# A change to a kernel

A Trainium2 kernel in Tile. Each change is traced through the code before it is run; then its result is given, and at the end why.

## The inputs

From the reference program:

~~~python
D_MODEL = 1024
BATCH = 1
SEQ = 512
DEPTH = 1
HG_HEADS = 8
HG_HEAD_DIM = 128
HG_WIDTH = HG_HEADS * HG_HEAD_DIM
HG_CHUNK = 64
LRU_WIDTH = D_MODEL
LRU_HEADS = 8
LRU_HEAD_DIM = LRU_WIDTH // LRU_HEADS
LRU_CONV = 4
LRU_C = 8.0
CONV_WIDTH = D_MODEL
CONV_KERNEL = 31
N_BRANCH = 3
D_FF = 2816
MIX_COLS = (4 * HG_WIDTH) + (2 * LRU_WIDTH) + (2 * CONV_WIDTH) + (N_BRANCH * D_MODEL)
kernel_name = "hybrid_hgrn2_rglru_conformer_macaron"
_first_inputs = setup_inputs
_narrow_inputs = setup_inputs
~~~

The reference program's inputs, by name, type and shape:

~~~text
x: float32 [1, 512, 1024]
norm_ffn1: float32 [1, 1024]
ffn1_w_in: float32 [1, 1024, 5632]
ffn1_w_out: float32 [1, 2816, 1024]
norm_mix: float32 [1, 1024]
w_in_mix: float32 [1, 1024, 11264]
b_in_mix: float32 [1, 11264]
hgrn_lb_logits: float32 [1, 1024]
hg_norm: float32 [1, 128]
lru_conv_w: float32 [1, 4, 1024]
lru_conv_b: float32 [1, 1024]
lru_gate_w: float32 [1, 2, 8, 128, 128]
lru_gate_b: float32 [1, 2, 1024]
lru_lambda: float32 [1, 1024]
cv_dw_w: float32 [1, 31, 1024]
cv_dw_b: float32 [1, 1024]
cv_ln_g: float32 [1, 1024]
cv_ln_b: float32 [1, 1024]
w_branch: float32 [1, 3, 1024, 1024]
w_out_mix: float32 [1, 1024, 1024]
norm_ffn2: float32 [1, 1024]
ffn2_w_in: float32 [1, 1024, 5632]
ffn2_w_out: float32 [1, 2816, 1024]
norm_final: float32 [1024]
~~~

## The kernel

This version passes the check below. Parts that the changes do not touch are left out, as marked.

~~~python
from collections import deque
from contextlib import ExitStack
from types import SimpleNamespace
import numpy as np
import concourse.bacc as bacc
import concourse.bass as bass
import concourse.tile as tile
from concourse import mybir
from concourse.bass_utils import run_bass_kernel_spmd
F32 = mybir.dt.float32
F32R = mybir.dt.float32r
U8 = mybir.dt.uint8
AF = mybir.ActivationFunctionType
ALU = mybir.AluOpType
P = 128
S = 512
D = 1024
KT = D // P
DFF = 2816
FT = DFF // P
NTOK = S // P
HEADS = 8
CONVK = 31
LRUK = 4
EPS = 1e-6
LN_EPS = 1e-5
LEVELS = [1, 2, 4, 8, 16]
SMALL = {}
_off = 0
for _n, _w in [("nf1", 8), ("nmx", 8), ("nf2", 8), ("bin", 88), ("lb", 8), ("hgn", 1),
               ("lcw", 32), ("lcb", 8), ("lgb", 16), ("lam", 8), ("cvw", 31 * 8), ("cvb", 8),
               ("lng", 8), ("lnb", 8)]:
    SMALL[_n] = (_off, _w)
    _off += _w
NSMALL = _off
MIX = {n: 8 * i for i, n in enumerate(["hq", "hf", "hi", "hg", "lx", "lg", "ca", "cb", "ga", "gb", "gc"])}
def mixer_order():
    order = []
    for i in range(8):
        order += [("m", MIX["ca"] + i), ("m", MIX["cb"] + i)]
    for i in range(8):
        order += [("m", MIX[n] + i) for n in ("lx", "lg", "hq", "hf", "hi", "hg")]
    for g, b in (("gb", "b1"), ("ga", "b0"), ("gc", "b2")):
        order += [("m", MIX[g] + n) for n in range(8)]
        order += [(b, n) for n in range(8)]
    order += [("o", n) for n in range(8)]
    return order
MIXER = mixer_order()
def _cols(w, n0):
    k = w.shape[0] // P
    return w[:, n0 * P:(n0 + 1) * P].reshape(k, P, P)
def pack_weights(f1i, f1o, wmx, wbr, wom, f2i, f2o):
    parts = []
    def ffn_in(wi, first):
        group = [_cols(wi, n) for j in range(first) for n in (j, FT + j)]
        if group:
            parts.append(np.stack(group, axis=1).reshape(-1, P, P))
        for j in range(first, FT):
            parts.append(_cols(wi, j))
            parts.append(_cols(wi, FT + j))
    ffn_in(f1i, 2)
    for n in range(KT):
        parts.append(_cols(f1o, n))
    for kind, n in MIXER:
        if kind == "m":
            parts.append(_cols(wmx, n))
        elif kind == "o":
            parts.append(_cols(wom, n))
        else:
            parts.append(_cols(wbr[int(kind[1])], n))
    ffn_in(f2i, 0)
    for half in range(2):
        parts.append(np.stack([_cols(f2o, n) for n in range(4 * half, 4 * half + 4)], axis=1).reshape(-1, P, P))
    w = np.concatenate(parts, axis=0)
    nb = w.shape[0]
    assert nb % 16 == 0
    w = w.reshape(nb // 16, 16, P, P).transpose(0, 2, 1, 3)
    return np.ascontiguousarray(w).reshape(nb // 16, P, 16 * P)
def pack_small(i):
    out = np.zeros((P, NSMALL), np.float32)
    def put(name, a):
        o, w = SMALL[name]
        out[:, o:o + w] = a
    col = lambda v: v.reshape(-1, P).T
    put("nf1", col(i["norm_ffn1"][0]))
    put("nmx", col(i["norm_mix"][0]))
    put("nf2", col(i["norm_ffn2"][0]))
    put("bin", col(i["b_in_mix"][0]))
    put("lb", col(i["hgrn_lb_logits"][0]))
    put("hgn", col(i["hg_norm"][0]))
    put("lcw", col(i["lru_conv_w"][0].reshape(-1)))
    put("lcb", col(i["lru_conv_b"][0]))
    put("lgb", col(i["lru_gate_b"][0].reshape(-1)))
    put("lam", col(i["lru_lambda"][0]))
    put("cvw", col(i["cv_dw_w"][0].reshape(-1)))
    put("cvb", col(i["cv_dw_b"][0]))
    put("lng", col(i["cv_ln_g"][0]))
    put("lnb", col(i["cv_ln_b"][0]))
    return out
def level_masks():
    m = np.zeros((P, len(LEVELS), 2, 64), np.float32)
    s = np.arange(P)
    for li, b in enumerate(LEVELS):
        for half in range(2):
            for j in range(P // (2 * b)):
                m[:, li, half, j * b:(j + 1) * b] = ((s // (2 * b) == j) & (s % (2 * b) // b == half))[:, None]
    return m.reshape(P, len(LEVELS) * P)
def view(a, off, *dims):
    return bass.AP(tensor=a.tensor, offset=a.offset + off, ap=[list(a.ap[0])] + [list(d) for d in dims])
class Kernel:
    NPAGES = 81
    CHUNK = 16
    UNIT = 8
    RBUFS = 2
    WBUFS = 4
    AHEAD = 2
    WPRIO = 20
    FPRIO = 200
    FILL = (4, 2, 5, 5)
    LGROUP = 4
    HGROUP = 2
    TAIL = (3, 7)
    WARM = 10
    MARK = 3
    def __init__(self, ctx, tc, d):
        self.tc, self.nc, self.d = tc, tc.nc, d
        self.const = ctx.enter_context(tc.tile_pool(name="const", bufs=1))
        self.ring = ctx.enter_context(tc.tile_pool(name="ring", bufs=1))
        self.pgs = ctx.enter_context(tc.tile_pool(name="pgs", bufs=1))
        self.tiny = ctx.enter_context(tc.tile_pool(name="tiny", bufs=2))
        self.ps = ctx.enter_context(tc.tile_pool(name="ps", bufs=4, space=bass.MemoryType.PSUM))
        self.free_pages = deque(range(self.NPAGES))
        self.uid = 0
        self.filler = deque()
        self.tails = deque()
        self.n_blocks = d["w"].shape[0] * self.CHUNK
        self.units = {}
        self.raws = {}
        self.next_unit = 0
        self.next_raw = 0
        self.blk = 0
    def name(self, s):
        self.uid += 1
        return f"{s}{self.uid}"
    def page(self, dt=F32, what="pg"):
        i = self.free_pages.popleft()
        t = self.pgs.tile([P, S], dt, tag=f"pg{i}", name=self.name(what))
        return (i, t)
    def drop(self, *pages):
        for p in pages:
            self.free_pages.append(p[0])
    def acc(self):
        return self.ps.tile([P, S], F32, tag="acc", name=self.name("acc"))
    def aux(self):
        return self.ps.tile([P, S], F32, tag="aux", name=self.name("aux"))
    def tn(self, w, what, bufs=2):
        return self.tiny.tile([P, w], F32, tag=what, name=self.name(what), bufs=bufs)
    def sm(self, name, i=0, w=1):
        o = SMALL[name][0] + i
        return self.small[:, o:o + w]
    def fetch(self):
        c = self.next_raw
        if c * self.CHUNK >= self.n_blocks:
            return
        raw = self.ring.tile([P, self.CHUNK, P], F32, tag="raw", name=f"raw{c}", bufs=self.RBUFS)
        self.nc.sync.dma_start(out=raw, in_=self.d["w"][c].rearrange("p (b n) -> p b n", n=P))
        self.raws[c] = raw
        self.next_raw += 1
    def fetch_part(self, i, blocks):
        c, o = divmod(i * blocks, self.CHUNK)
        if o == 0:
            self.raws[c] = self.ring.tile([P, self.CHUNK, P], F32, tag="raw", name=f"raw{c}", bufs=self.RBUFS)
            self.next_raw = c + 1
        self.nc.sync.dma_start(out=self.raws[c][:, o:o + blocks, :],
                               in_=self.d["w"][c, :, o * P:(o + blocks) * P].rearrange("p (b n) -> p b n", n=P))
    def split_unit(self):
        with self.tc.high_priority(offset=self.WPRIO):
            self._split_unit()
    def _split_unit(self):
# ... lines 180 to 188 left out
        raw = self.raws[c][:, o:o + self.UNIT, :]
        hi = self.ring.tile([P, self.UNIT, P], F32R, tag="whi", name=f"whi{u}", bufs=self.WBUFS)
        lo = self.ring.tile([P, self.UNIT, P], F32R, tag="wlo", name=f"wlo{u}", bufs=self.WBUFS)
        step = self.UNIT // 2 if u < 2 else self.UNIT
        for a in range(0, self.UNIT, step):
            z = slice(a, a + step)
            i = nc.scalar.activation(out=hi[:, z, :], in_=raw[:, z, :], func=AF.Copy)
            if u == self.MARK:
                self.mark = i
            self.last_lo = nc.vector.tensor_tensor(out=lo[:, z, :], in0=raw[:, z, :], in1=hi[:, z, :].bitcast(F32),
                                                   op=ALU.subtract)
        self.units[u] = (hi, lo)
# ... lines 201 to 204 left out
    def wblock(self):
        u, o = divmod(self.blk, self.UNIT)
        while self.next_unit <= min(u + self.AHEAD, self.n_blocks // self.UNIT - 1):
            self.split_unit()
        self.blk += 1
        self.units.pop(u - 1, None)
        hi, lo = self.units[u]
        return hi[:, o, :], lo[:, o, :]
    def gemm(self, ops, out):
        nc = self.nc
        n = len(ops)
        for k, (xh, xl) in enumerate(ops):
            hi, lo = self.wblock()
            nc.tensor.matmul(out, lhsT=hi, rhs=xh[1], start=(k == 0), stop=False)
            nc.tensor.matmul(out, lhsT=hi, rhs=xl[1], start=False, stop=False)
            self.last_mm = nc.tensor.matmul(out, lhsT=lo, rhs=xh[1], start=False, stop=(k == n - 1))
    def gemm_group(self, ops, outs):
        nc = self.nc
        n = len(ops)
        for k, (xh, xl) in enumerate(ops):
            for out in outs:
                hi, lo = self.wblock()
                nc.tensor.matmul(out, lhsT=hi, rhs=xh[1], start=(k == 0), stop=False)
                nc.tensor.matmul(out, lhsT=hi, rhs=xl[1], start=False, stop=False)
                self.last_mm = nc.tensor.matmul(out, lhsT=lo, rhs=xh[1], start=False, stop=(k == n - 1))
    def behind(self, *ins):
        st = ExitStack()
        for i in ins:
            st.enter_context(self.tc.issue_after(getattr(i, "ins", i)))
        return st
    def wrow(self):
        u, o = divmod(self.blk, self.UNIT)
        self.wblock()
        self.blk += 3
        hi, lo = self.units[u]
        flat = lambda t: t[:, o:o + 4, :].rearrange("p b n -> p (b n)")
        return flat(hi), flat(lo)
    def run_filler(self, k):
        tc = self.tc
        at = tc.cur_priority
        tc.cur_priority = at + self.FPRIO
        with self.behind(self.last_lo):
            while k > 0 and self.filler:
                self.filler.popleft()()
                k -= 1
        tc.cur_priority = at
    def split(self, src, func=None):
        nc = self.nc
        hi = self.page(F32R, "hi")
        lo = self.page(F32R, "lo")
        nc.scalar.activation(out=hi[1], in_=src, func=AF.Copy)
        nc.vector.tensor_tensor(out=lo[1], in0=src, in1=hi[1].bitcast(F32), op=ALU.subtract)
        return hi, lo
    def split_scaled(self, src, g):
        nc = self.nc
        hi = self.page(F32R, "hi")
        lo = self.page(F32R, "lo")
        nc.scalar.activation(out=hi[1], in_=src, func=AF.Identity, scale=g)
        nc.vector.scalar_tensor_tensor(out=lo[1], in0=src, scalar=g, in1=hi[1].bitcast(F32),
                                       op0=ALU.mult, op1=ALU.subtract)
        return hi, lo
    def sq_start(self):
        self.sqacc = None
    def sq_add(self, src):
        nc = self.nc
        sq = self.page(F32, "sq")
        nc.scalar.activation(out=sq[1], in_=src, func=AF.Square)
        if self.sqacc is None:
            self.sqacc = sq
        else:
            nc.vector.tensor_tensor(out=self.sqacc[1], in0=self.sqacc[1], in1=sq[1], op=ALU.add)
            self.drop(sq)
    def rstd_tok(self, ps_col, n, eps, w=NTOK, what="rst"):
        nc = self.nc
        v = self.tn(w, "var")
        r = self.tn(w, what)
        nc.vector.tensor_scalar(out=v, in0=ps_col, scalar1=1.0 / n, scalar2=eps, op0=ALU.mult, op1=ALU.add)
        nc.gpsimd.tensor_tensor(out=r, in0=v, in1=self.mhalf[:, :w], op=ALU.pow)
        return r
    def tok_sums(self, src):
        nc = self.nc
        ps = self.aux()
        for t in range(NTOK):
            nc.tensor.matmul(ps[:, t:t + 1], lhsT=src[:, t * P:(t + 1) * P], rhs=self.ones[:, 0:1],
                             start=True, stop=True)
        return ps[:, :NTOK]
    def tok_bcast(self, col):
        nc = self.nc
        parts = self.tiny.tile([P, 2, NTOK], F32R, tag="cs", name=self.name("cs"), bufs=2)
# ... lines 294 to 301 left out
        ps = self.aux()
        with self.behind(self.last_mm):
            for i, dg in enumerate(pages):
                nc.tensor.matmul(ps, lhsT=self.ones_r, rhs=dg[1], start=(i == 0), stop=(i == 1))
# ... lines 306 to 309 left out
    def stats(self):
        sums = self.tok_sums(self.sqacc[1])
        self.rtok = self.rstd_tok(sums, D, EPS, what="rln")
        self.drop(self.sqacc)
        self.sqacc = None
    def spread_sums(self, parts):
        ps = self.aux()
        with self.behind(self.last_mm):
            for i, p in enumerate(parts):
                self.nc.tensor.matmul(ps, lhsT=self.ones_r, rhs=p[1], start=(i == 0), stop=(i == 1))
        self.drop(*parts)
        return ps
    def load(self):
        nc, d = self.nc, self.d
        self.small = self.const.tile([P, NSMALL], F32, name="small")
        self.ident = self.const.tile([P, P], F32, name="ident")
        self.ones = self.const.tile([P, P], F32, name="ones")
        self.mhalf = self.const.tile([P, 8], F32, name="mhalf")
        self.masks = self.const.tile([P, len(LEVELS), 256], U8, name="masks")
        nc.gpsimd.memset(self.ones, 1.0)
        nc.gpsimd.memset(self.mhalf, -0.5)
        self.ones_r = self.const.tile([P, P], F32R, name="ones_r")
        nc.scalar.activation(out=self.ones_r, in_=self.ones, func=AF.Copy)
        warm = self.const.tile([P, 1], F32, name="warm")
        nc.scalar.activation(out=warm, in_=self.mhalf[:, 0:1], func=AF.Sigmoid)
        ps = self.aux()
        for _ in range(self.WARM):
            nc.tensor.matmul(ps[:, :P], lhsT=self.ones, rhs=self.ones, start=True, stop=True)
        self.x = []
        for k in range(KT):
            self.x.append(self.page(F32, "x"))
        nc.scalar.dma_start(out=self.small[:, :8], in_=d["small"][:, :8])
        for k in range(KT):
            nc.sync.dma_start(out=self.x[k][1], in_=d["x"][:, k, :])
            self.fetch_part(k, 4)
        nc.sync.dma_start(out=self.small[:, 8:], in_=d["small"][:, 8:])
        nc.sync.dma_start(out=self.ident, in_=d["ident"])
        self.mask_src = [self.page(F32, "mk") for _ in range(2)]
        nc.sync.dma_start(out=self.mask_src[0][1], in_=d["masks"][:, :S])
        nc.sync.dma_start(out=self.mask_src[1][1][:, :P], in_=d["masks"][:, S:])
    def prepare(self):
        nc = self.nc
        t = lambda n: self.const.tile([P, 8], F32, name=n)
        lb, oml = t("lb"), t("oml")
        m, e, s = t("lb_m"), t("lb_e"), t("lb_s")
        l = self.sm("lb", 0, 8)
        tt, ts = nc.vector.tensor_tensor, nc.vector.tensor_scalar
        nc.vector.tensor_copy(out=m, in_=l)
# ... lines 358 to 365 left out
        self.lb, self.oml = lb, oml
        for li in range(len(LEVELS)):
            mk = self.mask_src[li // 4][1]
            nc.vector.tensor_copy(
                out=self.masks[:, li, :].rearrange("p (c r n) -> p c r n", c=2, r=2),
                in_=view(mk, li % 4 * P, [64, 2], [0, 2], [1, 64]))
        self.drop(*self.mask_src)
        lam = self.sm("lam", 0, 8)
        a, u, u2, pz, base = t("sp_a"), t("sp_u"), t("sp_u2"), t("sp_p"), t("sp_b")
        nc.gpsimd.memset(base, float(np.e))
# ... lines 376 to 393 left out
        self.nbf = t("nbf")
        ts(out=self.nbf, in0=self.sm("bin", MIX["hf"], 8), scalar1=-1.0, scalar2=None, op0=ALU.mult)
    def enter_raw(self, gain):
        self.op = []
        for k in range(KT):
            self.op.append(self.split_scaled(self.x[k][1], self.sm(gain, k)))
    def enter_stats(self):
        self.sq_start()
        for k in range(KT):
            self.sq_add(self.x[k][1])
    def ffn_in(self, first):
# ... lines 405 to 409 left out
        if first:
            early = [self.acc(), self.acc(), self.aux(), self.aux()]
            self.gemm_group(self.op, early)
            with self.behind(self.mark):
                self.enter_stats()
            self.stats()
        ready = deque(early[i:i + 2] for i in range(0, len(early), 2))
        for j in range(FT):
            if rstd is None or not ready:
                pg = self.acc()
                self.gemm(self.op, pg)
# ... lines 421 to 442 left out
    def ffn_out(self, h, rstd, next_gain):
# ... lines 444 to 450 left out
        for n in range(KT):
# ... lines 452 to 456 left out
            self.drop(t)
            self.op.append(self.split_scaled(self.x[n][1], self.sm(next_gain, n)))
            self.sq_add(self.x[n][1])
        for o in h:
# ... lines 461 to 478 left out
    def last(self, h):
        nc = self.nc
        tt, ts = nc.vector.tensor_tensor, nc.vector.tensor_scalar
        stt = nc.vector.scalar_tensor_tensor
        gain = [self.page(F32, "gain") for _ in range(2)]
        for g in range(2):
            nc.sync.dma_start(out=gain[g][1], in_=self.d["nfin"][:, g * S:(g + 1) * S].to_broadcast([P, S]))
        rh = self.const.tile([P, NTOK], F32, name="rh")
        ts(out=rh, in0=self.rtok, scalar1=0.5, scalar2=None, op0=ALU.mult)
        def mm(ps, k, t, hi, lo):
            xh, xl = h[k]
            a, b = xh[1][:, t * P:(t + 1) * P], xl[1][:, t * P:(t + 1) * P]
            nc.tensor.matmul(ps, lhsT=a, rhs=hi, start=(k == 0), stop=False)
            nc.tensor.matmul(ps, lhsT=a, rhs=lo, start=False, stop=False)
            nc.tensor.matmul(ps, lhsT=b, rhs=hi, start=False, stop=(k == FT - 1))
        def evac(ps, t, g, z, total):
            x, w = self.xt[t][g][1][:, z], gain[g][1][:, z]
            stt(out=x, in0=ps[:, z], scalar=rh[:, t:t + 1], in1=x, op0=ALU.mult, op1=ALU.add)
            junk, s1 = self.page(F32, "junk"), self.tn(1, "s1", 4)
            nc.scalar.activation(out=junk[1][:, z], in_=x, func=AF.Square, accum_out=s1)
            self.drop(junk)
            tt(out=x, in0=x, in1=w, op=ALU.mult)
            v = self.tn(1, "sv", 6)
            if total is None:
                ts(out=v, in0=s1, scalar1=1.0 / D, scalar2=EPS, op0=ALU.mult, op1=ALU.add)
            else:
                stt(out=v, in0=s1, scalar=1.0 / D, in1=total, op0=ALU.mult, op1=ALU.add)
            return v
        ps = [self.acc() for _ in range(NTOK)]
# ... lines 508 to 521 left out
        for t, z, p in parts:
# ... lines 523 to 530 left out
            for g in range(2):
                x = self.xt[t][g][1]
                if g == 0:
                    nc.scalar.activation(out=x, in_=x, func=AF.Copy, scale=r)
                else:
                    ts(out=x, in0=x, scalar1=r, scalar2=None, op0=ALU.mult)
                eng = nc.scalar if g == 0 else nc.sync
                eng.dma_start(out=self.d["y"][t * P:(t + 1) * P, g * S:(g + 1) * S], in_=x)
    def conv_glu(self, i, pa, pb, rstd):
        nc = self.nc
        b_a, b_b = self.sm("bin", MIX["ca"] + i), self.sm("bin", MIX["cb"] + i)
        sg, cu = self.page(F32, "sg"), self.page(F32, "cu")
        if rstd is not None:
            za, zb = self.page(F32, "za"), self.page(F32, "zb")
            nc.vector.tensor_tensor(out=zb[1], in0=pb, in1=rstd[1], op=ALU.mult)
# ... lines 546 to 552 left out
        self.cv.append(cv)
        w = lambda k: self.sm("cvw", k * 8 + i)
        def first():
            nc.scalar.activation(out=cv[1], in_=cu[1], func=AF.Identity, bias=self.sm("cvb", i),
                                 scale=w(CONVK - 1))
        def tap(k):
            s = CONVK - 1 - k
            nc.vector.scalar_tensor_tensor(out=cv[1][:, s:], in0=cu[1][:, :S - s], scalar=w(k),
                                           in1=cv[1][:, s:], op0=ALU.mult, op1=ALU.add)
        self.filler.append(first)
        for k in range(CONVK - 2, -1, -1):
            self.filler.append(lambda k=k: tap(k))
        self.filler.append(lambda: self.drop(cu))
    def lru_front(self, i, px, pg):
        nc = self.nc
        stt, tt = nc.vector.scalar_tensor_tensor, nc.vector.tensor_tensor
        lx, xb = self.page(F32, "lx"), self.page(F32, "xb")
        nc.scalar.activation(out=lx[1], in_=px, func=AF.Identity, bias=self.sm("bin", MIX["lx"] + i))
        w = lambda k: self.sm("lcw", k * 8 + i)
        nc.scalar.activation(out=xb[1], in_=lx[1], func=AF.Identity, bias=self.sm("lcb", i), scale=w(3))
        for k in range(2, -1, -1):
            s = 3 - k
            stt(out=xb[1][:, s:], in0=lx[1][:, :S - s], scalar=w(k), in1=xb[1][:, s:], op0=ALU.mult, op1=ALU.add)
        self.drop(lx)
        xh, xl = self.split(xb[1])
        z, e = self.page(F32, "z"), self.page(F32, "e")
        b = self.sm("bin", MIX["lg"] + i)
        nc.scalar.activation(out=z[1], in_=pg, func=AF.Identity, bias=b)
        nc.scalar.activation(out=e[1], in_=pg, func=AF.Square, bias=b)
        stt(out=e[1], in0=e[1], scalar=1.0 / 0.044715, in1=z[1], op0=ALU.add, op1=ALU.mult)
        nc.scalar.activation(out=e[1], in_=e[1], func=AF.Sigmoid, scale=float(2 * np.sqrt(2 / np.pi) * 0.044715))
        tt(out=z[1], in0=z[1], in1=e[1], op=ALU.mult)
        self.drop(e)
        def gates():
            r, g = self.page(F32, "r"), self.page(F32, "gt")
            for q, dst in ((0, r), (1, g)):
                ps = self.aux()
                o = (i % 2) * 2 + q
                wh, wl = [w[1][:, o * P:(o + 1) * P] for w in self.gw[i // 2]]
                with self.behind(self.last_mm):
                    nc.tensor.matmul(ps, lhsT=wh, rhs=xh[1], start=True, stop=False)
                    nc.tensor.matmul(ps, lhsT=wh, rhs=xl[1], start=False, stop=False)
                    nc.tensor.matmul(ps, lhsT=wl, rhs=xh[1], start=False, stop=True)
                nc.scalar.activation(out=dst[1], in_=ps, func=AF.Sigmoid, bias=self.sm("lgb", q * 8 + i))
            tt(out=g[1], in0=g[1], in1=xb[1], op=ALU.mult)
            self.drop(xb, xh, xl)
            return r, g, z
        return gates
    def lru_back(self, group, out):
        nc = self.nc
        stt, tt = nc.vector.scalar_tensor_tensor, nc.vector.tensor_tensor
        th = {}
        def tanh():
            for i, (r, g, z) in group:
                th[i] = self.page(F32, "th")
                nc.scalar.activation(out=th[i][1], in_=r[1], func=AF.Tanh, scale=self.cpos[:, i:i + 1])
        def exp():
            for i, (r, g, z) in group:
                nc.scalar.activation(out=r[1], in_=r[1], func=AF.Exp, scale=self.cneg[:, i:i + 1])
        def square():
            for i, (r, g, z) in group:
                t = th[i]
                a2 = self.page(F32, "a2")
                nc.scalar.activation(out=a2[1], in_=r[1], func=AF.Square)
                stt(out=t[1], in0=a2[1], scalar=1.0, in1=t[1], op0=ALU.add, op1=ALU.mult)
                self.drop(a2)
        def sqrt():
            for i, (r, g, z) in group:
                nc.scalar.activation(out=th[i][1], in_=th[i][1], func=AF.Sqrt)
        def scan(i, r, g, z):
            t = th[i]
            tt(out=g[1], in0=g[1], in1=t[1], op=ALU.mult)
            nc.vector.tensor_tensor_scan(out=t[1], data0=r[1], data1=g[1], initial=0.0, op0=ALU.mult, op1=ALU.add)
            tt(out=z[1], in0=z[1], in1=t[1], op=ALU.mult)
            out.append(z)
            self.drop(t, r, g)
        return [tanh, exp, square, sqrt] + [lambda i=i, x=x: scan(i, *x) for i, x in group]
    def silu_bias(self, ps, b, what):
        nc = self.nc
        sg = self.page(F32, what)
        nc.scalar.activation(out=sg[1], in_=ps, func=AF.Sigmoid, bias=b)
        nc.vector.scalar_tensor_tensor(out=sg[1], in0=ps, scalar=b, in1=sg[1], op0=ALU.add, op1=ALU.mult)
        return sg
    def hgrn_front(self, h, pq, pf, pv, pg):
        nc = self.nc
        bias = lambda n: self.sm("bin", MIX[n] + h)
        lb, oml = self.lb[:, h:h + 1], self.oml[:, h:h + 1]
        s = SimpleNamespace()
        parts = lambda a, b: ((a[:, :S // 2], b[:, :S // 2]), (a[:, S // 2:], b[:, S - 1:S // 2 - 1:-1]))
        s.q, s.f, s.k, s.v = [self.page(F32, n) for n in ("q", "f", "k", "v")]
        for o, i in parts(s.q[1], pq):
            nc.scalar.activation(out=o, in_=i, func=AF.Sigmoid, bias=bias("hq"))
            nc.vector.scalar_tensor_tensor(out=o, in0=i, scalar=bias("hq"), in1=o, op0=ALU.add, op1=ALU.mult)
        for o, i in parts(s.f[1], pf):
            nc.scalar.activation(out=o, in_=i, func=AF.Sigmoid, bias=bias("hf"))
        for o, i in parts(s.k[1], pf):
            nc.scalar.activation(out=o, in_=i, func=AF.Sigmoid, bias=self.nbf[:, h:h + 1], scale=-1.0)
        nc.scalar.activation(out=s.f[1], in_=s.f[1], func=AF.Identity, bias=lb, scale=oml)
        nc.scalar.activation(out=s.k[1], in_=s.k[1], func=AF.Identity, scale=oml)
        for o, i in parts(s.v[1], pv):
            nc.scalar.activation(out=o, in_=i, func=AF.Identity, bias=bias("hi"))
        s.gate = self.silu_bias(pg, bias("hg"), "gate")
        return s
    def level_update(self, s, m):
        tt = self.nc.vector.tensor_tensor
        T, nb, J, H = s.T, S // m, P // m, S // 2
        if m < 64:
            qv = view(s.q[1], m - 1, [H + 2 - m, 2], [2 * m, J], [1, m])
        else:
            qv = view(s.q[1], m - 1, [H + 1 - m, 2], [P, J], [1, m + 1])
        n = qv.shape[3]
# ... lines 664 to 671 left out
    def level_mm(self, s, m):
        nc = self.nc
        pl = self.aux()
        H = S // 2
# ... lines 676 to 687 left out
    def level_mix(self, s, li, m):
        H = S // 2
        self.nc.scalar.activation(out=s.mix.rearrange("p (j b i) -> p j b i", b=2, i=m),
                                  in_=view(s.k[1], 0, [2 * m, P // m], [m + H, 2], [1, m]), func=AF.Copy)
    def level_store(self, s, li, m, pl):
        nc = self.nc
        dg, H = s.dg[1], S // 2
        if m < 32:
            nc.vector.copy_predicated(
                out=view(dg, m - 1, [H + 2 - m, 2], [2 * m, P // m], [1, m]),
                mask=self.masks[:, li, :].rearrange("p (c j i) -> p c j i", c=2, i=m),
                data=pl[:, :H].rearrange("p (c j i) -> p c j i", c=2, i=m))
        elif m == 32:
            for p in range(4):
                z, c, j = slice(32 * p, 32 * p + 32), p % 2, p // 2
                nc.scalar.activation(out=view(dg[z], c * (H + 2 - m) + m - 1 + 64 * j, [P, 2], [1, m]),
                                     in_=view(pl[z], c * P + m * j, [64, 2], [1, m]), func=AF.Copy)
        else:
            n = m + 2
            for c in range(2):
                z, y = (slice(0, m), slice(m, P)) if c == 0 else (slice(m, P), slice(0, m))
                nc.scalar.activation(out=view(dg[z], c * (H + 1 - m) + m - 1, [P, 2], [1, m + 1]),
                                     in_=view(pl[z], 2 * n * c, [n, 2], [1, m + 1]), func=AF.Copy)
                nc.scalar.activation(out=view(dg[y], c * (H + 1 - P) + P - 1, [P, 2]),
                                     in_=view(pl[y], 2 * n * c + n - 1, [n, 2]), func=AF.Copy)
    def window(self, s):
        nc = self.nc
        H, n = S // 2, 66
        T, q = s.T, s.q[1]
        s.win = self.tiny.tile([P, NTOK * n], F32, tag="win", name=self.name("win"), bufs=2)
        last = view(q, P - 1, [H + 1 - P, 2], [P, 2])
        nc.vector.tensor_copy(out=view(s.win[:, :], n - 1, [2 * n, 2], [n, 2]), in_=last)
        nc.vector.tensor_tensor(out=last, in0=last, in1=view(T, 1, [3, 2], [2, 2]), op=ALU.mult)
        nc.scalar.activation(out=view(s.win[:, :], 0, [2 * n, 2], [n, 2], [1, n - 1]),
                             in_=view(q, 63, [H - 63, 2], [P, 2], [1, n - 1]), func=AF.Copy)
    def backwards(self, heads, step):
        out = {}
        last = None
        for s in reversed(heads):
            with self.behind(last) if last is not None else ExitStack():
                out[id(s)], last = step(s)
        return [out[id(s)] for s in heads]
    def hgrn(self, heads, side):
        nc = self.nc
        stt, tt = nc.vector.scalar_tensor_tensor, nc.vector.tensor_tensor
        tsl = lambda a, t: a[:, t * P:(t + 1) * P]
        def flip(s):
            pt = self.aux()
            for t in range(NTOK):
                i = nc.tensor.transpose(tsl(pt, t), tsl(s.v[1], t), self.ident)
            return pt, i
        for s, pt in zip(heads, self.backwards(heads, flip)):
            nc.scalar.activation(out=s.v[1], in_=pt, func=AF.Copy)
            s.dg, s.td = self.page(F32, "dgs"), self.page(F32, "td")
            nc.gpsimd.memset(s.dg[1], 0.0)
            s.T, s.toff = s.f[1], 0
        mx = self.page(F32, "mx")
        for i, s in enumerate(heads):
            s.mix = mx[1][:, i * (S // 2):(i + 1) * (S // 2)]
        for li, m in enumerate(LEVELS + [32, 64]):
            if m == 64:
                for s in heads:
                    self.window(s)
            else:
                for s in heads:
                    self.level_mix(s, li, m)
            pls = self.backwards(heads, lambda s: self.level_mm(s, m))
            for s, pl in zip(heads, pls):
                self.level_store(s, li, m, pl)
                self.level_update(s, m)
            if li == 0:
                for s in heads:
                    self.drop(s.f)
            if li and side:
                side.popleft()()
        order = (0, 1, 3, 2)
        self.drop(mx)
        while side:
            side.popleft()()
        def flip_k(s):
            pk = self.aux()
            for t in range(NTOK - 1):
                i = nc.tensor.transpose(tsl(pk, t), tsl(s.k[1], order[t]), self.ident)
            return pk, i
        for s, pk in zip(heads, self.backwards(heads, flip_k)):
            nc.scalar.activation(out=s.k[1][:, :3 * P], in_=pk[:, :3 * P], func=AF.Copy)
        def states(s):
            pv = self.aux()
            for t in range(NTOK - 1):
                i = nc.tensor.matmul(tsl(pv, t), lhsT=tsl(s.k[1], t), rhs=tsl(s.v[1], order[t]),
                                     start=True, stop=True)
            return pv, i
        for s, pv in zip(heads, self.backwards(heads, states)):
            s.st = self.page(F32, "st")
            nc.scalar.activation(out=tsl(s.st[1], 0), in_=tsl(pv, 0), func=AF.Copy)
            for t in range(1, NTOK - 1):
                z = order[t]
                stt(out=tsl(s.st[1], t), in0=tsl(s.st[1], t - 1), scalar=s.T[:, z:z + 1], in1=tsl(pv, t),
                    op0=ALU.mult, op1=ALU.add)
        def result(s):
            po = self.aux()
            for t in range(NTOK):
                z = order[t]
                i = nc.tensor.matmul(tsl(po, z), lhsT=tsl(s.dg[1], z), rhs=tsl(s.v[1], z), start=True, stop=(t == 0))
                if t:
                    i = nc.tensor.matmul(tsl(po, z), lhsT=tsl(s.q[1], z), rhs=tsl(s.st[1], t - 1),
                                         start=False, stop=True)
            return po, i
        pos = self.backwards(heads, result)
        for s, po in zip(heads, pos):
            self.drop(s.q, s.k, s.td, s.st, s.dg, s.v)
            o, ss = self.page(F32, "junk"), self.tn(NTOK, "ss")
            for t in range(NTOK):
                nc.scalar.activation(out=tsl(o[1], t), in_=tsl(po, t), func=AF.Square, accum_out=ss[:, t:t + 1])
            r = self.rstd_tok(ss, P, EPS)
            tt(out=o[1].rearrange("p (t n) -> p t n", n=P), in0=po.rearrange("p (t n) -> p t n", n=P),
               in1=r.unsqueeze(2).to_broadcast([P, NTOK, P]), op=ALU.mult)
            self.tails.append((o, s.gate))
    def run_tails(self):
        nc = self.nc
        if not self.tails:
            return
        tails = list(self.tails)
        self.tails.clear()
        tsl = lambda a, t: a[:, t * P:(t + 1) * P]
        def flip(x):
            pt = self.aux()
            for t in range(NTOK):
                i = nc.tensor.transpose(tsl(pt, t), tsl(x[0][1], t), self.ident)
            return pt, i
        with self.behind(self.last_mm, self.last_lo):
            for (o, gate), pt in zip(tails, self.backwards(tails, flip)):
                self.drop(o)
                for g, x in ((gate[1][:, :S // 2], pt[:, :S // 2]), (gate[1][:, S // 2:], pt[:, S - 1:S // 2 - 1:-1])):
                    nc.vector.scalar_tensor_tensor(out=g, in0=x, scalar=self.sm("hgn"), in1=g,
                                                   op0=ALU.mult, op1=ALU.mult)
    def layer_norm(self):
        nc = self.nc
        tt, ts = nc.vector.tensor_tensor, nc.vector.tensor_scalar
        acc = self.page(F32, "lnacc")
        tt(out=acc[1], in0=self.cv[0][1], in1=self.cv[1][1], op=ALU.add)
        for i in range(2, KT):
            tt(out=acc[1], in0=acc[1], in1=self.cv[i][1], op=ALU.add)
        parts = self.split(acc[1])
        self.drop(acc)
        mub = self.page(F32, "bc")
        nc.scalar.activation(out=mub[1], in_=self.spread_sums(parts), func=AF.Copy, scale=1.0 / D)
        self.sq_start()
        for i in range(KT):
            tt(out=self.cv[i][1], in0=self.cv[i][1], in1=mub[1], op=ALU.subtract)
            self.sq_add(self.cv[i][1])
        self.drop(mub)
        r = self.rstd_tok(self.tok_sums(self.sqacc[1]), D, LN_EPS)
        self.lnr = self.tok_bcast(r)
        self.drop(self.sqacc)
        self.sqacc = None
    def ln_silu(self, i):
# ... lines 845 to 847 left out
        tt(out=c[1], in0=c[1], in1=self.lnr[1], op=ALU.mult)
        g, b = self.sm("lng", i), self.sm("lnb", i)
        sg = self.page(F32, "sg")
        nc.scalar.activation(out=sg[1], in_=c[1], func=AF.Sigmoid, bias=b, scale=g)
        nc.scalar.activation(out=c[1], in_=c[1], func=AF.Identity, bias=b, scale=g)
        tt(out=sg[1], in0=sg[1], in1=c[1], op=ALU.mult)
        y = self.split(sg[1])
        self.drop(sg, c)
        return y
    def mixer(self, next_gain):
        nc = self.nc
        tt, stt = nc.vector.tensor_tensor, nc.vector.scalar_tensor_tensor
        order = iter(MIXER)
        self.cv = []
        raw = self.op
        self.gw = []
        u = None
        rstd = None
        def proj(name, i, ops):
            assert next(order) == ("m", MIX[name] + i)
            p = self.acc()
            self.gemm(ops, p)
            self.run_filler(self.fill)
            return p
        self.fill = 0
        for i in range(KT):
            ops = raw if i < 2 else u
            pa = proj("ca", i, ops)
            if i == 0:
                self.stats()
            pb = proj("cb", i, ops)
            if i == 0:
                rstd = self.tok_bcast(self.rtok)
            self.conv_glu(i, pa, pb, rstd if i < 2 else None)
            if i == 0:
                u = []
                for k in range(KT):
                    t = self.page(F32, "un")
                    stt(out=t[1], in0=self.x[k][1], scalar=self.sm("nmx", k), in1=rstd[1],
                        op0=ALU.mult, op1=ALU.mult)
                    u.append(self.split(t[1]))
                    self.drop(t)
            if i == 1:
                for o in raw:
                    self.drop(*o)
                self.drop(rstd)
                for j in range(4):
                    g = self.page(F32, "gw")
                    nc.sync.dma_start(out=g[1], in_=self.d["gw"][:, j, :])
                    self.gw.append(self.split(g[1]))
                    self.drop(g)
            self.fill = self.FILL[0]
        self.fill = self.FILL[1]
        ya, yb, group, pair, side = [], [], [], [], deque()
        for i in range(KT):
            px = proj("lx", i, u)
            pg = proj("lg", i, u)
            lru_gates = self.lru_front(i, px, pg)
            p = []
            for n in range(4):
                p.append(proj(("hq", "hf", "hi", "hg")[n], i, u))
                if n == 0:
                    group.append((i, lru_gates()))
                    if len(group) == self.LGROUP:
                        side = deque(self.lru_back(group, yb))
                        group = []
                    if i % 2:
                        self.drop(*self.gw[i // 2])
                if n == self.TAIL[0]:
                    self.run_tails()
            pair.append(self.hgrn_front(i, *p))
            if len(pair) == self.HGROUP:
                self.hgrn(pair, side)
                ya += [s.gate for s in pair]
                pair = []
        merged, mops = [], []
        def gate(gname, n):
            pg = proj(gname, n, u)
            sg = self.page(F32, "sg")
            nc.scalar.activation(out=sg[1], in_=pg, func=AF.Sigmoid, bias=self.sm("bin", MIX[gname] + n))
            return sg
        def splits(y):
            out = []
            for t in y:
                out.append(self.split(t[1]))
                self.drop(t)
            return out
        def branch(b, y, gates, after=None):
            for n in range(KT):
                sg = gates[n]
                assert next(order) == (f"b{b}", n)
                pb = self.acc()
                self.gemm(y, pb)
                self.run_filler(self.fill)
                if len(merged) <= n:
                    tt(out=sg[1], in0=pb, in1=sg[1], op=ALU.mult)
                    merged.append(sg)
                else:
                    tt(out=sg[1], in0=pb, in1=sg[1], op=ALU.mult)
                    tt(out=merged[n][1], in0=merged[n][1], in1=sg[1], op=ALU.add)
                    self.drop(sg)
                if after:
                    after(n)
            for o in y:
                self.drop(*o)
        self.fill = self.FILL[2]
        gates, ops = [], []
        for n in range(KT):
            gates.append(gate("gb", n))
            if n == self.TAIL[1] - 1:
                self.run_tails()
            ops += splits(yb[n:n + 1])
        yb = ops
        branch(1, yb, gates)
        self.fill = self.FILL[3]
        gates, ops = [], []
        for n in range(KT):
            gates.append(gate("ga", n))
            ops += splits(ya[n:n + 1])
        ya = ops
        self.run_filler(len(self.filler))
        self.layer_norm()
        yc = []
        branch(0, ya, gates, lambda n: yc.append(self.ln_silu(n)))
        self.drop(self.lnr)
        def to_op(n):
            mops.append(self.split(merged[n][1]))
            self.drop(merged[n])
        gates = [gate("gc", n) for n in range(KT)]
        for o in u:
            self.drop(*o)
        branch(2, yc, gates, to_op)
        self.op = []
        self.sq_start()
        for n in range(KT):
            assert next(order) == ("o", n)
            po = self.acc()
            self.gemm(mops, po)
            tt(out=self.x[n][1], in0=po, in1=self.x[n][1], op=ALU.add)
            self.op.append(self.split_scaled(self.x[n][1], self.sm(next_gain, n)))
            self.sq_add(self.x[n][1])
        for o in mops:
            self.drop(*o)
    def run(self):
        self.load()
        self.enter_raw("nf1")
        h, rstd = self.ffn_in(2)
        self.ffn_out(h, rstd, "nmx")
        self.mixer("nf2")
        self.x_token_major()
        h, rstd = self.ffn_in(0)
        self.last(h)
def build(arrays):
    nc = bacc.Bacc("TRN2", target_bir_lowering=False, num_devices=1, dynamic_dma_scratch_size=2048)
    d = {}
    for n, a in arrays.items():
        d[n] = nc.dram_tensor(n, a.shape, mybir.dt.from_np(a.dtype), kind="ExternalInput").ap()
    d["y"] = nc.dram_tensor("y", (S, D), F32, kind="ExternalOutput").ap()
    with tile.TileContext(nc) as tc, ExitStack() as ctx:
        Kernel(ctx, tc, d).run()
    return nc
def pack(i):
    gw = i["lru_gate_w"][0]
    gw = gw.transpose(2, 1, 0, 3).reshape(P, 16 * P)
    return {
        "x": np.ascontiguousarray(i["x"][0].T.reshape(KT, P, S).transpose(1, 0, 2)),
        "w": pack_weights(i["ffn1_w_in"][0], i["ffn1_w_out"][0], i["w_in_mix"][0], i["w_branch"][0],
                          i["w_out_mix"][0], i["ffn2_w_in"][0], i["ffn2_w_out"][0]),
# ... lines 1016 to 1021 left out
def kernel(**inputs):
    i = {k: np.asarray(v) for k, v in inputs.items()}
    arrays = pack(i)
    nc = build(arrays)
    r = run_bass_kernel_spmd(nc, [arrays], core_ids=[0])
    y = r.results[0]["y"]
    return np.asarray(y).reshape(1, S, D)
~~~

## The check

Each version is built for the chip and then run in the instruction-level simulator with its race detector on. The run must end, and the outputs must be finite and agree with the reference within bounds. A version can fail by a data race, a semaphore race, a deadlock, NaN or inf, wrong values, a read of memory that it has not written, or a refusal by the build. The simulator fills memory that was never written with NaN and refuses most reads of bytes that still belong to an earlier tile. Tile gives a tile its slot at its first write; tiles of one tag take their slots in the order in which the code first writes them, while other ready work may be reordered; a deadlock over slots is found when the kernel is built.

## Change 1, to the kernel above

~~~diff
--- before.py
+++ after.py
@@ -108,7 +108,7 @@
 def view(a, off, *dims):
     return bass.AP(tensor=a.tensor, offset=a.offset + off, ap=[list(a.ap[0])] + [list(d) for d in dims])
 class Kernel:
-    NPAGES = 81
+    NPAGES = 120
     CHUNK = 16
     UNIT = 8
     RBUFS = 2
@@ -119,7 +119,6 @@
     FILL = (4, 2, 5, 5)
     LGROUP = 4
     HGROUP = 2
-    TAIL = (3, 7)
     WARM = 10
     MARK = 3
     def __init__(self, ctx, tc, d):
@@ -132,7 +131,7 @@
         self.free_pages = deque(range(self.NPAGES))
         self.uid = 0
         self.filler = deque()
-        self.tails = deque()
+        self.steps = None
         self.n_blocks = d["w"].shape[0] * self.CHUNK
         self.units = {}
         self.raws = {}
@@ -144,7 +143,7 @@
         return f"{s}{self.uid}"
     def page(self, dt=F32, what="pg"):
         i = self.free_pages.popleft()
-        t = self.pgs.tile([P, S], dt, tag=f"pg{i}", name=self.name(what))
+        t = self.pgs.tile([P, S], dt, tag=f"pg{i%70}", name=self.name(what))
         return (i, t)
     def drop(self, *pages):
         for p in pages:
@@ -722,9 +721,9 @@
                              in_=view(q, 63, [H - 63, 2], [P, 2], [1, n - 1]), func=AF.Copy)
     def backwards(self, heads, step):
         out = {}
-        last = None
+        last = self.last_mm
         for s in reversed(heads):
-            with self.behind(last) if last is not None else ExitStack():
+            with self.behind(last):
                 out[id(s)], last = step(s)
         return [out[id(s)] for s in heads]
     def hgrn(self, heads, side):
@@ -741,6 +740,7 @@
             s.dg, s.td = self.page(F32, "dgs"), self.page(F32, "td")
             nc.gpsimd.memset(s.dg[1], 0.0)
             s.T, s.toff = s.f[1], 0
+        yield
         mx = self.page(F32, "mx")
         for i, s in enumerate(heads):
             s.mix = mx[1][:, i * (S // 2):(i + 1) * (S // 2)]
@@ -760,6 +760,7 @@
                     self.drop(s.f)
             if li and side:
                 side.popleft()()
+            yield
         order = (0, 1, 3, 2)
         self.drop(mx)
         while side:
@@ -771,6 +772,7 @@
             return pk, i
         for s, pk in zip(heads, self.backwards(heads, flip_k)):
             nc.scalar.activation(out=s.k[1][:, :3 * P], in_=pk[:, :3 * P], func=AF.Copy)
+        yield
         def states(s):
             pv = self.aux()
             for t in range(NTOK - 1):
@@ -784,6 +786,7 @@
                 z = order[t]
                 stt(out=tsl(s.st[1], t), in0=tsl(s.st[1], t - 1), scalar=s.T[:, z:z + 1], in1=tsl(pv, t),
                     op0=ALU.mult, op1=ALU.add)
+        yield
         def result(s):
             po = self.aux()
             for t in range(NTOK):
@@ -794,6 +797,7 @@
                                          start=False, stop=True)
             return po, i
         pos = self.backwards(heads, result)
+        tails = []
         for s, po in zip(heads, pos):
             self.drop(s.q, s.k, s.td, s.st, s.dg, s.v)
             o, ss = self.page(F32, "junk"), self.tn(NTOK, "ss")
@@ -802,25 +806,20 @@
             r = self.rstd_tok(ss, P, EPS)
             tt(out=o[1].rearrange("p (t n) -> p t n", n=P), in0=po.rearrange("p (t n) -> p t n", n=P),
                in1=r.unsqueeze(2).to_broadcast([P, NTOK, P]), op=ALU.mult)
-            self.tails.append((o, s.gate))
-    def run_tails(self):
-        nc = self.nc
-        if not self.tails:
-            return
-        tails = list(self.tails)
-        self.tails.clear()
-        tsl = lambda a, t: a[:, t * P:(t + 1) * P]
-        def flip(x):
+            tails.append((o, s.gate))
+        yield
+        def flip_o(x):
             pt = self.aux()
             for t in range(NTOK):
                 i = nc.tensor.transpose(tsl(pt, t), tsl(x[0][1], t), self.ident)
             return pt, i
-        with self.behind(self.last_mm, self.last_lo):
-            for (o, gate), pt in zip(tails, self.backwards(tails, flip)):
-                self.drop(o)
-                for g, x in ((gate[1][:, :S // 2], pt[:, :S // 2]), (gate[1][:, S // 2:], pt[:, S - 1:S // 2 - 1:-1])):
-                    nc.vector.scalar_tensor_tensor(out=g, in0=x, scalar=self.sm("hgn"), in1=g,
-                                                   op0=ALU.mult, op1=ALU.mult)
+        for (o, gate), pt in zip(tails, self.backwards(tails, flip_o)):
+            self.drop(o)
+            for g, x in ((gate[1][:, :S // 2], pt[:, :S // 2]), (gate[1][:, S // 2:], pt[:, S - 1:S // 2 - 1:-1])):
+                stt(out=g, in0=x, scalar=self.sm("hgn"), in1=g, op0=ALU.mult, op1=ALU.mult)
+    def advance(self):
+        if self.steps is not None and next(self.steps, self) is self:
+            self.steps = None
     def layer_norm(self):
         nc = self.nc
         tt, ts = nc.vector.tensor_tensor, nc.vector.tensor_scalar
@@ -867,6 +866,7 @@
             assert next(order) == ("m", MIX[name] + i)
             p = self.acc()
             self.gemm(ops, p)
+            self.advance()
             self.run_filler(self.fill)
             return p
         self.fill = 0
@@ -913,13 +913,12 @@
                         group = []
                     if i % 2:
                         self.drop(*self.gw[i // 2])
-                if n == self.TAIL[0]:
-                    self.run_tails()
             pair.append(self.hgrn_front(i, *p))
             if len(pair) == self.HGROUP:
-                self.hgrn(pair, side)
+                assert self.steps is None
+                self.steps = self.hgrn(pair, side)
                 ya += [s.gate for s in pair]
-                pair = []
+                pair, side = [], deque()
         merged, mops = [], []
         def gate(gname, n):
             pg = proj(gname, n, u)
@@ -938,6 +937,7 @@
                 assert next(order) == (f"b{b}", n)
                 pb = self.acc()
                 self.gemm(y, pb)
+                self.advance()
                 self.run_filler(self.fill)
                 if len(merged) <= n:
                     tt(out=sg[1], in0=pb, in1=sg[1], op=ALU.mult)
@@ -954,8 +954,6 @@
         gates, ops = [], []
         for n in range(KT):
             gates.append(gate("gb", n))
-            if n == self.TAIL[1] - 1:
-                self.run_tails()
             ops += splits(yb[n:n + 1])
         yb = ops
         branch(1, yb, gates)
~~~

### Trace

1. Hunks in order.
   - `NPAGES` goes from 81 to 120: 120 page indices in `free_pages`.
   - `TAIL` is removed; `self.tails` is replaced by `self.steps = None`.
   - `page()` uses `tag=f"pg{i%70}"`: 70 tags in pool `pgs`, bufs=1, so indices i and i+70 share one slot for i in 0..49.
   - `backwards` starts from `self.last_mm` instead of `None`.
   - `hgrn` becomes a generator with `yield`s. The tail flip moves into it as `flip_o`, and `run_tails` goes.
   - `advance()` is added and called in `proj` and in `branch` after each gemm.
   - The mixer stores `self.steps = self.hgrn(pair, side)` and resets `side`.
   - Both `run_tails` calls are removed.

2. Space. The pages now need 70 tags of 512 fp32, 2 KiB per partition each, so 140 KiB. Before there were 81 tags, 162 KiB. The total shrinks, so there is no space question here.

3. Which indices are handed out? `free_pages` is a FIFO: `popleft()` takes, and `drop` appends on the right. With `deque(range(120))`, the first 120 calls of `page` return 0, 1, 2, ..., 119 in order, whatever has been dropped meanwhile. The 71st call therefore returns index 70, with tag `pg0`.

4. Who holds `pg0`? In `load`, the first calls are `self.x.append(self.page(F32, "x"))` for k = 0..7. So x[0] is index 0 (`pg0`) and x[7] is index 7 (`pg7`). Next, `mask_src` takes 8 and 9. `enter_raw` then calls `split_scaled` eight times, two pages each: 10 to 25.

5. First trips of `ffn_in(2)`. `enter_stats` calls `sq_add` eight times, one page each: eight more pops, although all but the first are dropped at once. That makes 34 pops apart from the temporaries. `last` reads `xh, xl = h[k]` with k up to FT - 1 = 21, so `h` holds 22 hi/lo pairs, 44 pages. Lines of `ffn_in` are left out, but its result has that form and `ffn_out` receives it from the same function. 34 + 44 = 78 pops at the least, so index 70 and its neighbours up to 77 are handed out no later than the end of the first `ffn_in`. Any temporaries only bring this earlier.

6. Is x[0] still needed when index 70 is first written? `ffn_out` contracts over `h` and has `self.op.append(self.split_scaled(self.x[n][1], self.sm(next_gain, n)))` for each n, on the residual stream. No printed line drops x before that point. The mixer also updates `self.x[n][1]` in place through `tt(out=self.x[n][1], in0=po, in1=self.x[n][1], op=ALU.add)`. The residual add of the first block needs the old x[0] after the gemm over all 22 pairs of `h`, so x[0] has accesses that come after every page of `h`.

7. What follows for the slot? The tile with index 70 has tag `pg0` and bufs=1. It gets its slot at its first write, which must wait until x[0]'s tile is released, after all accessors of x[0]. Among those are the `ffn_out` accesses. They wait on the gemm over `h`, and that gemm waits on the page of index 70, or on a temporary that feeds `h`. The chain is: first write of page 70, release of x[0], `ffn_out` on x[0], gemm over `h`, page 70. That is a cycle, and the `high_priority` and `run_filler` priorities cannot break it, since every edge is data or slot. Indices 71 to 77 meet x[1] to x[7] the same way.

8. Could index 70 fall on a page that nothing in `h` needs? The pops inside the loop are `h` pairs, the temporaries that make them, or broadcast pages of the rstd. Pages 70 to 77 are eight consecutive pops, and x[0] to x[7] all live on. For the cycle to be absent, all eight would have to be dead ends, while at least 44 of the pops are `h` itself. The left-out lines do not open that escape.

9. Generator counts. One `yield` follows the flip, seven follow the levels, and one each follows flip_k, states and result: 11 yields. Two heads have 2 * 6 = 12 `proj` calls. After the pair is stored at i=1, i=2 and i=3 give 12 `advance` calls; the twelfth runs the tail and ends with the sentinel `self`, setting `steps` to None. `assert self.steps is None` holds at i=3, 5 and 7.

10. The last pair runs through the `gb` phase. `side` at i=7 holds tanh, exp, square, sqrt and four scans. Advance 2 runs li=0 and pops nothing; advances 3 to 8 run li=1 to 6 and pop one entry each; advance 9 empties the rest. `gate("gb", n)` makes advance n+1 before `ops += splits(yb[n:n+1])`. Does `yb[4]` exist at n=4? Advance 5 has popped only three entries, none of them a scan, so `yb` has length 4 and the slice is empty. At n=5 the length is 4, at n=6 it is 5 and at n=7 it is 6, so each slice is empty. `ops` ends with four pairs, and `branch(1, yb, gates)` contracts over 4 of 8 blocks, with `self.blk` then 32 blocks behind per eight outputs. That is a second fault, of wrong values, seen only if a run takes place.

11. `backwards` with `self.last_mm`: every caller comes after a `gemm`, which sets it, so the name exists. `flip_o` writes `aux` PSUM by transposes, and the Vector engine reads it with one PSUM input and `g` in SBUF. That operand placement is legal by the PSUM page of the Trainium skill, which bars only a second tensor input from PSUM.

12. Weighing. The slot cycle of step 7 stands on every schedule and is found when the schedule is built, before any simulation. The short `ops` of step 10 is equally certain but would show only as a finite mismatch later. The forecast is a deadlock over the `pg0` to `pg7` slots during the first feed-forward block.

Verdict before the run: it deadlocks (chance of passing: 2 in 100).

### Result

The version deadlocked.

~~~text
DeadlockException: Deadlock detected!
Tile sg95_895 (needed by I-897, InstActivation from kernel.py::432) is waiting for a slot of tag 'pg0' of pool 'pgs' (bufs=1); all of that tag's slots are held by x2_92.
Tile g100_964 (needed by I-966, InstTensorTensor from kernel.py::431) is waiting for a slot of tag 'pg3' of pool 'pgs' (bufs=1); all of that tag's slots are held by x5_95.
Tile raw14_1078 (needed by I-1079, InstDMACopy from kernel.py::165) is waiting for a slot of tag 'raw' of pool 'ring' (bufs=2); all of that tag's slots are held by raw12_938, raw13_1008.
Tile acc105_1003 (needed by I-1010, InstMatmult from kernel.py::217) is waiting for a slot of tag 'acc' of pool 'ps' (bufs=4); all of that tag's slots are held by acc104_974, acc93_863, acc98_904, acc99_933.
Tile g106_1034 (needed by I-1036, InstTensorTensor from kernel.py::431) is waiting for a slot of tag 'pg7' of pool 'pgs' (bufs=1); all of that tag's slots are held by x9_99.
Tile whi25_1074 (needed by I-1076, InstActivation from kernel.py::194) is waiting for a slot of tag 'whi' of pool 'ring' (bufs=4); all of that tag's slots are held by whi21_934, whi22_975, whi23_1004, whi24_1045.
If the tiles on a line above must be live at the same time, raise bufs= for their tag or give some of them another tag.
  line 1023, in kernel: nc = build(arrays)
  line 1004, in build: with tile.TileContext(nc) as tc, ExitStack() as ctx:
~~~

## Trying a fix

Step 7 found this: sg95, g100 and g106 wait for pg0, pg3 and pg7, held by x2, x5 and x9, which are x[0], x[3] and x[7]. `i%70` causes it. Distinct tags within the old 81 pages are needed; step 10's short `yb` needs mending too.

~~~diff
--- before.py
+++ after.py
@@ -109,5 +109,5 @@
     return bass.AP(tensor=a.tensor, offset=a.offset + off, ap=[list(a.ap[0])] + [list(d) for d in dims])
 class Kernel:
-    NPAGES = 120
+    NPAGES = 81
     CHUNK = 16
     UNIT = 8
@@ -144,5 +144,5 @@
     def page(self, dt=F32, what="pg"):
         i = self.free_pages.popleft()
-        t = self.pgs.tile([P, S], dt, tag=f"pg{i%70}", name=self.name(what))
+        t = self.pgs.tile([P, S], dt, tag=f"pg{i}", name=self.name(what))
         return (i, t)
     def drop(self, *pages):
@@ -759,5 +759,5 @@
                 for s in heads:
                     self.drop(s.f)
-            if li and side:
+            for _ in range(min(2, len(side)) if li else 0):
                 side.popleft()()
             yield
@@ -955,6 +955,5 @@
         for n in range(KT):
             gates.append(gate("gb", n))
-            ops += splits(yb[n:n + 1])
-        yb = ops
+        yb = splits(yb)
         branch(1, yb, gates)
         self.fill = self.FILL[3]
~~~

Each index owns its tag, so a page is reused only after `drop`, and the 162 KiB of pages fitted before. Two `side` entries per level empty all eight by advance 6, before `splits(yb)`. Splitting inside the `gb` loop would need an 82nd page at n=3; after the loop, the counted mixer peak is 78, at `lru_gates` for i=4 and in the `gb` phase. Unprinted temporary pages are the remaining risk, with three spare. Chance of passing: 85 in 100.

The patched version passed the check.

The run confirms that the patched version builds and agrees with the reference; no chip ran it. The patch cures the fault while keeping the generator. It gives up the 120 indices and the `yb` splits between `gb` gates. No run tested either `yb` hunk alone, and the counts behind the peak of 78 pages, which `lru_gates` for i=7 and `branch(1, yb, gates)` reach too, and behind the 82nd page are likely only, resting partly on left-out lines such as those of `conv_glu` and `level_update`.

## Why change 1 failed

By the message and Tile, a tag with bufs=1 holds one live tile. One tag per index protected the kernel before: an index, and with it its tag, came to a new page only after `drop`.

The second fault, mended before it showed, has a rule from Python: a slice past a list's end is short and raises nothing. Formerly `hgrn` emptied `side` before the `gb` gates, so `yb` was complete.

On a chip. The build stops while the instructions are being ordered, so no program exists and nothing reaches a chip.

The trace in hindsight. The forecast was right. Steps 3 to 7 decided it: 34 pops and 44 pages of `h` make 78, so index 70 falls inside the first feed-forward block. Steps 5 to 8 rested partly on the left-out lines of `ffn_in` and `ffn_out`; the result settles that the blocked tiles it lists for pool `pgs` are `sg` and `g` temporaries. Step 10's second fault recounts correctly (`yb` has 4, 4, 5 and 6 entries at n=4 to 7), but no run showed it.

To carry over. When a change folds the indices of a page allocator onto fewer tags, check whether more pages than a tag's `bufs` can be live on it at the same time, and whether an older page's last use depends on the page that waits for the slot. When it also spreads a producer over later steps, count what a consumer's slice finds at each step.
